# A change to a kernel

A Trainium2 kernel in raw Bass. Each change is traced through the code before it is run; then its result is given, and at the end why.

## The inputs

From the reference program:

~~~python
D_MODEL = 2048
BATCH = 1
SEQ = 512
DEPTH = 1
DEC_BATCH = 8
DEC_SEQ = 16
PAST_LEN = 512
CHUNK = 64
CONV_DIM = 1024
CONV_WIDTH = 31
DN_HEADS = 8
DN_DK = 128
DN_DV = 128
DN_KEY = DN_HEADS * DN_DK
DN_VAL = DN_HEADS * DN_DV
DN_CONV_WIDTH = 4
DN_CONV_CH = 2 * DN_KEY + DN_VAL
N_BRANCH = 2
PEER_HEADS = 8
PEER_QDIM = 256
PEER_HALF = PEER_QDIM // 2
N_KEYS = 128
N_EXPERTS = N_KEYS * N_KEYS
PEER_TOPK = 16
PEER_BLOCK = 64
EPS = 1e-6
IN_SPLITS = (2 * CONV_DIM, DN_CONV_CH, DN_HEADS, DN_HEADS, DN_VAL, N_BRANCH * D_MODEL)
IN_DIM = sum(IN_SPLITS)
kernel_name = 'streaming_conv_gdn_peer'
_drawn_inputs = setup_inputs
def setup_inputs(seed: int = 0) -> dict:
    key = jax.random.key(seed)
    ks = jax.random.split(key, 32)
    f32 = jnp.float32
    def nrm(k, shape, s):
        return jax.random.normal(k, shape, f32) * s
    L = DEPTH
    dt = jnp.exp(jax.random.uniform(ks[13], (L, DN_HEADS), f32, np.log(1e-3), np.log(1e-1)))
    return {
        'x_prompt': nrm(ks[0], (BATCH, SEQ, D_MODEL), 1.0),
        'x_sample': nrm(ks[1], (DEC_BATCH, DEC_SEQ, D_MODEL), 1.0),
        'state_conformer_conv': nrm(ks[2], (L, DEC_BATCH, CONV_WIDTH - 1, CONV_DIM), 0.5),
        'state_delta_conv': nrm(ks[3], (L, DEC_BATCH, DN_CONV_WIDTH - 1, DN_CONV_CH), 1.0),
        'state_delta': nrm(ks[4], (L, DEC_BATCH, DN_HEADS, DN_DK, DN_DV), 0.1),
        'norm_mix_g': 1.0 + nrm(ks[5], (L, D_MODEL), 0.02),
        'w_in': nrm(ks[6], (L, D_MODEL, IN_DIM), D_MODEL ** -0.5),
        'conv_dw_w': nrm(ks[7], (L, CONV_WIDTH, CONV_DIM), CONV_WIDTH ** -0.5),
        'conv_dw_b': nrm(ks[8], (L, CONV_DIM), 0.02),
        'conv_ln_g': 1.0 + nrm(ks[9], (L, CONV_DIM), 0.02),
        'conv_ln_b': nrm(ks[10], (L, CONV_DIM), 0.02),
        'conv_pw2': nrm(ks[11], (L, CONV_DIM, D_MODEL), CONV_DIM ** -0.5),
        'dn_conv_w': nrm(ks[12], (L, DN_CONV_WIDTH, DN_CONV_CH), DN_CONV_WIDTH ** -0.5),
        'dn_a_log': jnp.log(jax.random.uniform(ks[14], (L, DN_HEADS), f32, 1.0, 16.0)),
        'dn_dt_bias': dt + jnp.log(-jnp.expm1(-dt)),
        'dn_norm_g': 1.0 + nrm(ks[15], (L, DN_DV), 0.02),
        'dn_w_o': nrm(ks[16], (L, DN_VAL, D_MODEL), DN_VAL ** -0.5),
        'w_out': nrm(ks[17], (L, D_MODEL, D_MODEL), D_MODEL ** -0.5),
        'norm_ffn_g': 1.0 + nrm(ks[18], (L, D_MODEL), 0.02),
        'peer_w_q': nrm(ks[19], (L, D_MODEL, PEER_HEADS * PEER_QDIM), D_MODEL ** -0.5),
        'peer_sub_keys': nrm(ks[20], (L, PEER_HEADS, 2, N_KEYS, PEER_HALF), PEER_HALF ** -0.5),
        'peer_u': nrm(ks[21], (L, N_EXPERTS, D_MODEL), D_MODEL ** -0.5),
        'peer_v': nrm(ks[22], (L, N_EXPERTS, D_MODEL), 0.5),
        'norm_final_g': 1.0 + nrm(ks[23], (D_MODEL,), 0.02),
    }
def setup_inputs(seed=0):
    import zlib
    import numpy as np
    out = dict(_drawn_inputs(seed))
    spreads = {}
    factors = {'conv_ln_b': 8.201,
     'dn_norm_g': 9.749,
     'norm_final_g': 23.699,
     'conv_dw_b': 2.795,
     'conv_ln_g': 3.432,
     'norm_ffn_g': 2.727}
    for name, (base, spread) in spreads.items():
        noise = np.random.default_rng([zlib.crc32(name.encode()), seed]).standard_normal(out[name].shape)
        drawn = base * np.exp(spread * noise) if base else spread * noise
        out[name] = __import__('jax').numpy.asarray(drawn.astype(out[name].dtype))
    for name, factor in factors.items():
        out[name] = (out[name] * factor).astype(out[name].dtype)
    return out
~~~

## The kernel

This version passes the check below. Parts that the changes do not touch are left out, as marked.

~~~python
from contextlib import ExitStack
import concourse.bass as bass
from concourse import mybir
P = 128
D = 2048
NP_TOK = 512
NB, NT = 8, 16
T = NP_TOK + NB * NT
TILES = T // P
PT = NP_TOK // P
KD = D // P
CONV = 1024
# ... lines 13 to 17 left out
TOPK = 16
NK = 128
# ... lines 20 to 24 left out
OCW = 256
# ... lines 26 to 35 left out
for _n, _w in (("mix_g", KD), ("conv_w", NC * CW), ("conv_b", NC), ("ln_g", NC), ("ln_b", NC),
# ... lines 37 to 42 left out
KINDS = ("q", "k", "v", "gate", "glu")
QPAD = NP_TOK + DCW - 1 + NB * (NT + DCW - 1)
CPAD = NP_TOK + CW - 1 + NB * (NT + CW - 1)
QLEN = QPAD - (DCW - 1)
CLEN = CPAD - (CW - 1)
DT = 3
TD = DT * P
# ... lines 50 to 56 stand in the diff
GRP = SLOTS * GT // CHUNKS
GTOK = 48
SELW = (3 * DT + 2 * GT) * SLOTS
UW = 2 * UNIT
GB = 8
HT = T // 2
GLN, GTILE = 8, 6
NGU = H + 2 * KD
RAWMOVE = 2 * len(KINDS) * NC + 2 * GLN + 2
def build(nc, x_prompt, x_sample, consts, params, conv_prefix, dconv_prefix, state_in, w_ba, w_first, w_units,
          keys, ffn_g, final_g, peer_u, peer_v, u_units, v_units,
          y_prompt, y_sample, conv_new_p, dconv_new_p, state_new_p, conv_new_s, dconv_new_s, state_new_s):
    with ExitStack() as ctx:
        first = ctx.enter_context(ExitStack())
        def sb(name, shape, dt=F32):
            return first.enter_context(nc.sbuf_tensor(name, shape, dt))
        dram = {n: nc.dram_tensor(n, shape, F32, kind="Internal").ap() for n, shape in (
            ("gates_T", (2 * KD, P, T)), ("qkv_dram", (3, P, H * T)), ("conv_dram", (P, NC * T)),
            ("x1_spill", (P, TILES * D)), ("xg_spill", (P, GT, D)), ("gates_dram", (CHUNKS, TD // GTOK, P, ET * GTOK)))}
        gates_T, qkv_dram, conv_dram, x1_spill, xg_spill, gates_dram = (
            dram[n] for n in ("gates_T", "qkv_dram", "conv_dram", "x1_spill", "xg_spill", "gates_dram"))
        first_sems = []
        def sem(name):
            first_sems.append(first.enter_context(nc.semaphore(name)))
# ... lines 81 to 87 stand in the diff
            xhi, xlo = (later.enter_context(nc.sbuf_tensor(n, [P, KD, TD], F32R)) for n in ("xhi", "xlo"))
        CT, QT, VT, KT, XHI, XLO, TM = 0, 5120, 10240, 15360, 20480, 30720, 40960
        HW = 8 * P
        RING = 5
        with ExitStack() as later:
            later.enter_context(nc.sbuf_tensor("first_below_vt", [P, VT], F32))
            hi5, lo5 = (later.enter_context(nc.sbuf_tensor(n, [P, RING, HW], F32R)) for n in ("hi5", "lo5"))
            xhi1, xlo1 = (later.enter_context(nc.sbuf_tensor(n, [P, KD, T], F32R)) for n in ("xhi1", "xlo1"))
        with ExitStack() as later:
            later.enter_context(nc.sbuf_tensor("first_below_kt", [P, KT], F32))
            hi2, lo2 = (later.enter_context(nc.sbuf_tensor(n, [P, 2, HW], F32R)) for n in ("hi2", "lo2"))
        with ExitStack() as later:
            ohi, clo, olo, chi = (later.enter_context(nc.sbuf_tensor(n, [P, 8, T], F32R)) for n in ("ohi", "clo", "olo", "chi"))
        KEEP = 20480
        keep = ctx.enter_context(nc.sbuf_tensor("keep", [P, KEEP], F32))
        ps = [ctx.enter_context(nc.psum_tensor(f"ps{i}", [P, 1024], F32)) for i in range(4)]
# ... lines 104 to 169 left out
        CACC = [CPB + CPAD, CPB + 2 * CPAD]
# ... lines 171 to 178 left out
        evac["gate"] = sem("evac_gate")
# ... lines 180 to 183 left out
        prefix_done["c"], cstate_out = (ctx.enter_context(nc.semaphore(n)) for n in ("prefix_done_c", "cstate_out"))
# ... lines 185 to 232 left out
        def _(sp):
# ... lines 234 to 241 left out
            for t in range(TILES):
                src = x_prompt[t * P:(t + 1) * P, :] if t < PT else x_sample
                sp.dma_start(xin[:, t, :], src).then_inc(ld_x[t], 16)
                if t == 0:
                    sp.dma_start(cst[:], consts).then_inc(ld_par, 16)
                    sp.dma_start(par[:], params).then_inc(ld_par, 16)
# ... lines 248 to 352 left out
            sp.wait_ge(gate_st, 16 * 2 * KD)
            sp.wait_ge(out_done, 32)
        @block.tensor
        def _(pe):
# ... lines 357 to 431 left out
            pe.wait_ge(evac["gate"], NC)
# ... lines 433 to 449 left out
            def delta(t, streams, w, tot, gates):
# ... lines 451 to 461 left out
                for g in range(2):
                    pe.matmul(ps[1][:, g * 512:(g + 1) * 512], ones, at(SLOT[3] + g * 512, 512), start=True, stop=True).then_inc(dd["rows"], 1)
# ... lines 464 to 473 left out
                for g in range(2):
                    pe.matmul(ps[1][:, g * 512:(g + 1) * 512], ones, at(SLOT[8] + g * 512, 512), start=True, stop=True).then_inc(dd["rows"], 1)
# ... lines 476 to 575 left out
        def _(act):
# ... lines 577 to 765 left out
            def delta(t, streams, w, tot, s, hi):
# ... lines 767 to 781 left out
                def xc(l):
                    for g in range(2):
# ... lines 784 to 788 left out
                        act.activation(xb[:, 4 * g:4 * g + 4, :], ps8(1)[:, 4 * g:4 * g + 4, :], ACT.Copy).then_inc(dd["xc"], 1)
# ... lines 790 to 796 left out
                def dlc():
                    w(dd["dl"], tot(1, 1))
                    act.activation(atl, ps8(3), ACT.Copy).then_inc(dd["dlc"], 1)
# ... lines 800 to 887 left out
        def _(v):
# ... lines 889 to 910 left out
            def low_x(n):
# ... lines 912 to 914 left out
                v.tensor_tensor(xlo1[:, k8, cols], xraw[t % 2][:, k8, :], xhi1[:, k8, cols].bitcast(F32), ALU.subtract).then_inc(x_lo, 1)
            def low(n, place, wait):
                wait(hi_done, n + 1)
                v.tensor_tensor(lo_w(place), raw_w(place), hi_w(place).bitcast(F32), ALU.subtract).then_inc(lo_done, 1)
# ... lines 919 to 957 left out
            def iteration(c, wait, more):
# ... lines 959 to 999 left out
                wait(evac["gate"], c + 1)
# ... lines 1001 to 1034 left out
                a0, a1 = (at(o, CPAD) for o in CACC)
# ... lines 1036 to 1044 left out
            v.tensor_tensor(cT, cT, mean, ALU.subtract).then_inc(ln_cent, 1)
# ... lines 1046 to 1052 left out
            def delta(t, streams, w, tot, gsrc, bsrc, lk, cols):
# ... lines 1054 to 1089 left out
                for l in range(lev):
# ... lines 1091 to 1097 left out
                    for g in range(2):
                        hs = slice(4 * g, 4 * g + 4)
                        if l < lev - 1:
# ... lines 1101 to 1103 left out
                            v.tensor_tensor(tb[:, hs, :], tb[:, hs, :], ps8(2)[:, hs, :], ALU.subtract).then_inc(dd["t"], 1)
# ... lines 1105 to 1109 left out
                        v.tensor_tensor(ttb[:, hs, :], ttb[:, hs, :], ps8(3)[:, hs, :], ALU.subtract).then_inc(dd["tt"], 1)
# ... lines 1111 to 1118 left out
                v.tensor_tensor(vc, vc, tb, ALU.subtract).then_inc(dd["r2"], 1)
# ... lines 1120 to 1171 left out
        def _(pool):
            def low(n):
# ... lines 1174 to 1176 left out
                pool.tensor_tensor(lo_w(n), raw_w(n), hi_w(n).bitcast(F32), ALU.subtract).then_inc(lo_done, 1)
# ... lines 1178 to 1209 left out
        class Stage:
            def __init__(self, name):
                self.name, self.mem, self.sems = name, ctx.enter_context(ExitStack()), []
                self.pace = {e: self.sem(f"pace_{e}") for e in ("sp", "act", "pe", "dve", "pool")}
                self.run = ctx.enter_context(ExitStack())
            def sb(self, name, shape, dt=F32):
                return self.mem.enter_context(nc.sbuf_tensor(f"{self.name}_{name}", shape, dt))
            def sem(self, name):
                self.sems.append(self.mem.enter_context(nc.semaphore(f"{self.name}_{name}")))
# ... lines 1219 to 1245 left out
                        sp.sem_clear(s)
        clear_semaphores(first_sems)
        first.close()
        def piece(a, k):
# ... lines 1250 to 1256 stand in the diff
        ring = [at(KT + i * D, UW) for i in range(2)]
        nsm = st.sb("nsm", [P, 4, TILES])
        iota_i, iota16 = st.sb("iota_i", [P, TOPK], mybir.dt.int32), st.sb("iota16", [P, TOPK])
        with ExitStack() as early:
            mhi, mlo = (early.enter_context(nc.sbuf_tensor(f"d_{n}", [P, KD, T], F32R)) for n in ("mhi", "mlo"))
            whi, wlo = (early.enter_context(nc.sbuf_tensor(f"d_{n}", [P, 2, UW], F32R)) for n in ("whi", "wlo"))
        of, cz = oT, at(MRING - 2 * KD * T + 8 * T, 8, T)
        mraw = [at(MRING + r * HW, HW) for r in range(2)]
        gin, mrow = at(MRING + 2 * HW, 2, T), at(MRING + 2 * HW + 2 * T, T)
        x1 = at(CT, TILES, D)
        gain, junk = (at(VT + i * D, D) for i in range(2))
        spans = [[VT + D, KT], [KT + 2 * UW, KEEP], [D * DT, VT]]
# ... lines 1269 to 1284 left out
        gate, ex = area(TILES, TOPK), area(TILES, TOPK)
# ... lines 1286 to 1329 left out
        def _(sp, st=st):
# ... lines 1331 to 1334 left out
            def gates(n):
                for j in range(2):
                    sp.dma_start(gin[:, j, :], gates_T[bass.ds(n + j * KD, 1)].rearrange("a p n -> p (a n)")).then_inc(gin_ld, 16)
# ... lines 1338 to 1370 left out
            for t in range(TILES):
                sp.wait_ge(wo_add, TILES * (NOC - 1) + t + 1 + TILES)
                sp.dma_start(x1_spill[:, t * D:(t + 1) * D], x1[:, t, :]).then_inc(x1_out[t], 16)
# ... lines 1374 to 1383 left out
        def _(pe, st=st):
            def merge_half(m, n, r, j, pieces=None):
                slot = m % 2 if type(m) is int else j
# ... lines 1387 to 1487 left out
            def query(i, r, first):
# ... lines 1489 to 1498 left out
                query_rows(r, TCOLS, 0, KD, True).then_inc(q_mm, 1)
# ... lines 1500 to 1507 left out
            query_rows(0, TCOLS[1:], 0, KD, True).then_inc(q_mm, 1)
# ... lines 1509 to 1514 left out
        def _(act, st=st):
            def merged(n):
                st.count(act, "act", mg_out, n + 1)
                act.activation(mhi[:, bass.ds(n, 1), :].rearrange("p a t -> p (a t)"), mrow, ACT.Copy).then_inc(m_hi, 1)
            def weight(m, r):
# ... lines 1520 to 1523 left out
                act.activation(whi[:, r, :], ring[r], ACT.Copy).then_inc(w_hi, 1)
            def merge_weight(m, j, ld):
# ... lines 1526 to 1528 left out
                act.activation(wlo[:, j, 0:HW], mraw[j], ACT.Copy).then_inc(mw_hi, 1)
            def split(dst, src, i, s):
                act.activation(dst[:, 2 * i:2 * i + 2, :], src[:, 2 * i:2 * i + 2, :], ACT.Copy).then_inc(s, 1)
# ... lines 1532 to 1553 left out
            def square(t):
# ... lines 1555 to 1557 left out
                act.activation(nsm[:, 2, t:t + 1], nsm[:, 0, t:t + 1], ACT.Sqrt, bias=nsm[:, 1, 0:1], scale=1.0 / D).then_inc(n_root, 1)
            def high_rows(t):
                for half in range(2):
                    act.wait_ge(n_tr, 2 * t + half + 1)
                    act.activation(rows_of(mhi, t, half), ps8(TR_BANK[2 * t + half]), ACT.Copy).then_inc(n_hi, 1)
            def query_weight(j, r):
# ... lines 1564 to 1568 left out
                act.activation(whi[:, r, :], ring[r], ACT.Copy).then_inc(w_hi, 1)
# ... lines 1570 to 1585 left out
            def exponent(h):
                st.count(act, "act", sel_pre, h + 1)
                act.activation(ex.rearrange("p t k -> p (t k)"), gate.rearrange("p t k -> p (t k)"), ACT.Exp).then_inc(sel_exp, 1)
            def scored(i, r, more):
                j = 2 * i + r
                st.count(act, "act", q_mm, j + 1)
                act.activation(qh.rearrange("p (a b) -> p a b", a=2), halves(ps[r][:]), ACT.Copy).then_inc(q_evac, 1)
# ... lines 1593 to 1596 left out
                act.activation(sc[r].rearrange("p a b -> p (a b)"), ps[2 + r][:, 0:T], ACT.Copy).then_inc(s_evac, 1)
# ... lines 1598 to 1609 left out
        def _(v, st=st):
            v.memset(nsm[:, 0, :], 0.0).then_inc(eps_set, 1)
            v.memset(nsm[:, 1, :], EPS).then_inc(eps_set, 1)
            def split_low(lo, src, hi, i, s_hi, s_lo):
                v.wait_ge(s_hi, i + 1)
                part = slice(2 * i, 2 * i + 2)
                v.tensor_tensor(lo[:, part, :], src[:, part, :], hi[:, part, :].bitcast(F32), ALU.subtract).then_inc(s_lo, 1)
# ... lines 1617 to 1621 left out
            def merge(n, r, halves_done):
# ... lines 1623 to 1631 left out
                lo, hi = (w[:, bass.ds(n, 1), :].rearrange("p a t -> p (a t)") for w in (mlo, mhi))
                v.tensor_tensor(lo, mrow, hi.bitcast(F32), ALU.subtract).then_inc(m_lo, 1)
# ... lines 1634 to 1641 left out
            def add(oc, t):
                st.count(v, "dve", wo_mm, oc * TILES + t + 1)
                part = x1[:, t, bass.ds(oc * OCW, OCW)]
                v.tensor_tensor(part, part, oc_bank(t), ALU.add).then_inc(wo_add, 1)
# ... lines 1646 to 1655 left out
            def low_rows(t):
                for half in range(2):
                    v.wait_ge(n_hi, 2 * t + half + 1)
                    v.tensor_tensor(rows_of(mlo, t, half), ps8(TR_BANK[2 * t + half]), rows_of(mhi, t, half).bitcast(F32), ALU.subtract).then_inc(n_lo, 1)
# ... lines 1660 to 1669 left out
            v.memset(gate, 0.0).then_inc(sel_pre, 1)
# ... lines 1671 to 1726 left out
            def shifts():
                v.tensor_tensor(gate, stf, stf[:, :, 0:1].to_broadcast([P, TILES, TOPK]), ALU.subtract).then_inc(sel_pre, 1)
# ... lines 1729 to 1860 left out
            v.tensor_copy(xlo[:, 0:XC // 2, :], mlo[:, 0:XC // 2, 0:TD]).then_inc(selected, 1)
        @block.gpsimd
        def _(pool, st=st):
# ... lines 1864 to 1866 left out
            with pool.Fori(0, MN) as n:
                for j in range(2):
                    st.count(pool, "pool", mw_hi, n * 2 + (j + 1))
                    pool.tensor_tensor(wlo[:, j, HW:2 * HW], mraw[j], wlo[:, j, 0:HW].bitcast(F32), ALU.subtract).then_inc(mw_lo, 1)
            pool.wait_ge(half_mm, MH)
            with pool.Fori(0, EN // 2) as i:
                for r in range(2):
                    st.count(pool, "pool", w_hi, 2 * i + r + 1)
                    st.count(pool, "pool", w_done, 2 * i + r + 1)
                    pool.tensor_tensor(wlo[:, r, :], ring[r], whi[:, r, :].bitcast(F32), ALU.subtract).then_inc(w_lo, 1)
            with pool.Fori(0, QN // 2) as i:
                for r in range(2):
                    st.count(pool, "pool", w_hi, 2 * i + (EN + r + 1))
                    for part in range(4):
                        cols = slice(part * UW // 4, (part + 1) * UW // 4)
                        ins = pool.tensor_tensor(wlo[:, r, cols], ring[r][:, cols], whi[:, r, cols].bitcast(F32), ALU.subtract)
                    ins.then_inc(w_lo, 1)
        st.end()
        def sb2(name, shape, dt=F32):
            return ctx.enter_context(nc.sbuf_tensor(name, shape, dt))
# ... lines 1887 to 1894 stand in the diff
        chosen2 = sel[:, 0:3 * DT * SLOTS].rearrange("p (a s) -> p a s", s=SLOTS)
# ... lines 1896 to 1901 stand in the diff
            for d in dims:
                n *= d
            w = work[:, off:off + n]
# ... lines 1905 to 1907 left out
        ROWS, RAW = KD * TD, KD * TD + 4 * D
        accT = wk(0, KD, TD)
        urow = [wk(ROWS + i * D, D) for i in range(2)]
# ... lines 1911 to 1916 stand in the diff
        PRE = 4
        pre = [rows2[:, i * UNIT:(i + 1) * UNIT] for i in range(PRE)]
# ... lines 1919 to 1925 stand in the diff
        pace2 = {e: sem2(f"pace2_{e}") for e in ("sp", "act", "pe", "dve", "pool")}
        def wait_count(eng, name, s, v):
            eng.wait_ge(s, v)
            eng.sem_inc(pace2[name], 1)
# ... lines 1930 to 1937 left out
        gelu_done, a_done, v_add, zeroed = (sem2(n) for n in ("gelu_done", "a_done", "v_add", "zeroed"))
        a_mul, a_hi, vhi_done, vlo_done = (sem2(n) for n in ("a_mul", "a_hi", "vhi_done", "vlo_done"))
# ... lines 1940 to 1944 left out
        vlast, vl_ld, f_gain = vraw + uraw, [sem2(f"vl_ld{i}") for i in range(4)], sem2("f_gain")
        f_eps, f_tr, f_add, f_ld, f_ready, f_sq, f_root, f_rs, f_y, f_out = (
            sem2("f_" + n) for n in ("eps", "tr", "add", "ld", "ready", "sq", "root", "rs", "y", "out"))
        NBB = GTOK // GB
        NGG = TD // GTOK
# ... lines 1950 to 1953 left out
        HALVES = NGG // 2
        LAST = CHUNKS - 1
        def is_first(c):
            return type(c) is int and c == 1
# ... lines 1958 to 1975 left out
        FIN_ORDER = [DT, *range(DT), DT + 1]
        @block2.sync
        def _(sp):
# ... lines 1979 to 1983 left out
            def gate_load(c):
                sp.dma_start(gbuf[:], gates_dram[bass.ds(c, 1)].rearrange("a n j x -> j (a n) x")).then_inc(gt_ld, 16)
# ... lines 1986 to 1988 left out
            for n in range(NGG):
# ... lines 1990 to 1992 left out
                if n == HALVES:
                    sp.wait_ge(g_out[0], 16 * (HALVES // 2))
                sp.dma_start(gates_dram[:, n].rearrange("c j x -> j c x"), stage[n % 2].rearrange("p (c e) t -> p c (e t)", e=ET)).then_inc(g_out[n % 2], 16)
                if n == HALVES:
                    sp.wait_ge(g_out[1], 16 * (HALVES // 2))
                    sp.dma_start(gbuf[:, 0:HALVES, :], gates_dram[0, 0:HALVES].rearrange("n j x -> j n x")).then_inc(g0_ld, 16)
            def phase(c, par, ut, vt, has_u):
                if is_first(c):
# ... lines 2001 to 2004 left out
                    sp.wait_ge(a_mul, SPLIT)
# ... lines 2006 to 2009 left out
                    sp.dma_start(rows2[:, 0:GT * D], x1_spill[:, DT * D:]).then_inc(x1g_ld, 16)
                elif has_u:
                    for j in range(NU):
                        wait_count(sp, "sp", lo_done, c * NU + j + 1)
                        sp.dma_start(uraw[j % 2], u_units[bass.ds(c * NU + j, 1)].rearrange("a p n -> p (a n)")).then_inc(un_ld[j % 2], 16)
                        if j == 2:
                            wait_count(sp, "sp", a_mul, c * SPLIT)
# ... lines 2017 to 2020 left out
            sp.wait_ge(v_mm, LAST * KD + 2 * 5 + 4)
            sp.dma_start(fin_dense.rearrange("p t d -> p (t d)"), x1_spill[:, 0:DT * D]).then_inc(f_ld, 16)
# ... lines 2023 to 2028 left out
        def _(pe):
# ... lines 2030 to 2044 left out
            def first_table(n, r, tile, bank, quarters=range(4)):
                half = r
                out = ps[0][:, bank * 512:bank * 512 + TD]
                if 0 in quarters:
                    wait_count(pe, "pe", hi_done, n + 1)
                    if half == 0:
                        wait_count(pe, "pe", gelu_done, tile + 1)
                h3, l3 = (w[:, r, :].rearrange("p (k c) -> p k c", k=8) for w in (whi, wlo))
                for quarter in quarters:
                    for m in range(6 * quarter, 6 * quarter + 6):
# ... lines 2055 to 2057 left out
                        else:
# ... lines 2059 to 2061 left out
                            mmi = pe.matmul(out, l3[:, k, :], xhi[:, 8 * half + k, :], start=False, stop=half == 1 and k == 7)
                if 3 in quarters:
                    mmi.then_inc(unit_free, 1)
# ... lines 2065 to 2072 left out
            def phase(c, par, ut, vt, has_u):
                for j in range(NU):
                    if has_u:
                        first_table(c * NU + j, j % 2, c * ET + j // 2, j // 2 % 2)
                    w4 = (vraw[j % 2] if has_u else vlast[j % 4]).rearrange("p (d e c) -> p d e c", d=2, e=ET)
                    if has_u:
# ... lines 2079 to 2081 left out
                    for q in range(2):
                        d = 2 * j + q
                        out = ps[1 + (d % 4) // 2][:, (d % 2) * 512:(d % 2) * 512 + TD]
                        wait_count(pe, "pe", v_add, c * KD + (d + 1 - KD))
# ... lines 2086 to 2102 stand in the diff
            for t in range(DT):
                for half in range(2):
                    n = 2 * t + half
                    if n >= 4:
# ... lines 2107 to 2111 left out
        def _(act):
            act.sem_inc(g_evac, 2)
            act.sem_inc(gelu_done, 2)
# ... lines 2115 to 2121 left out
            def high_pre(m):
                act.wait_ge(pre_ld[m % PRE], 16 * (m // PRE) + 16)
                act.wait_ge(unit_free, m + 1)
                act.activation(whi[:, m % 2, :], pre[m % PRE], ACT.Copy).then_inc(hi_done, 1)
            def second_table(n, r):
                act.dma_start(vraw[r], v_units[bass.ds(n, 1)].rearrange("a p n -> p (a n)")).then_inc(vn_ld[r], 16)
# ... lines 2128 to 2130 left out
            for n in range(NGG):
                if n >= 2:
                    act.wait_ge(g_out[n % 2], 16 * (n // 2))
                if n >= HALVES + 2:
                    act.wait_ge(g_mul, n - HALVES - 1)
                for b in range(NBB):
# ... lines 2137 to 2143 left out
                    act.activation(stage[n % 2][:, :, b * GB:(b + 1) * GB],
                                   ps[2 + q % 2][:].rearrange("p (b i) -> p i b", b=GB), ACT.Copy).then_inc(g_evac, 1)
                    unit = q // 4 - 1
                    if q % 4 == 0 and 0 <= unit < NU:
                        if unit + 2 < NU:
                            high_pre(unit + 2)
# ... lines 2150 to 2156 stand in the diff
                wait_count(act, "act", un_ld[r], ld)
                wait_count(act, "act", unit_free, n + 1)
                act.activation(whi[:, r, :], uraw[r], ACT.Copy).then_inc(hi_done, 1)
            def gelu_tile(n, r):
                wait_count(act, "act", unit_free, n * 2 + 4)
                wait_count(act, "act", a_done, n + 1)
# ... lines 2163 to 2169 stand in the diff
                if last is None:
                    wait_count(act, "act", vn_ld[r], ld)
# ... lines 2172 to 2181 stand in the diff
                act.activation(act_w[:], hid[:], ACT.Gelu_apprx_tanh).then_inc(ggelu, 1)
            def root(i):
                act.wait_ge(f_ready, i + 1)
                act.activation(fin_junk, fin_rows(FIN_ORDER[i]), ACT.Square, accum_out=fin_small[:, 0, i:i + 1]).then_inc(f_sq, 1)
                act.wait_ge(f_sq, i + 1)
                act.activation(fin_small[:, 1, i:i + 1], fin_small[:, 0, i:i + 1], ACT.Sqrt, bias=fin_eps[:, 0:1], scale=1.0 / D).then_inc(f_root, 1)
            def phase(c, par, ut, vt, has_u):
                first = is_first(c)
                for j in range(NU):
                    if not has_u and j == 4:
# ... lines 2192 to 2204 left out
                    if has_u and not (j == NU - 1 and is_last(c)):
# ... lines 2206 to 2208 left out
                            high(c * NU + (j + 1), (j + 1) % 2, c * (8 * NU) + (16 * ((j + 1) // 2) + 16 - 16 * NU))
                    if j % 2 == 0 and (has_u if j else not first):
                        gelu_tile(c * ET + (j // 2 - 1), (j // 2 + 1) % 2)
                    if j == 0 and vt is not None:
# ... lines 2213 to 2221 stand in the diff
                root(i)
        @block2.vector
        def _(v):
            v.memset(fin_small[:], 0.0)
            v.memset(fin_eps[:], EPS).then_inc(f_eps, 1)
            v.wait_ge(sel_tr, 1)
            for a in range(3):
                v.tensor_copy(selT[:, a, :], ps[a // 2][:, (a % 2) * 512:(a % 2) * 512 + TD]).then_inc(sel_cp, 1)
            v.wait_ge(sel_cp, 3)
            v.sem_inc(a_done, 2)
            v.sem_inc(lo_done, 2)
            v.wait_ge(iota_ready, 2)
            iota_b = iota_k[:].unsqueeze(1).to_broadcast([P, GB, NK])
            def group(q, r):
                tok, early = bass.ds(q * GB, GB), bass.ds(q * GB, GB // 2)
                wait_count(v, "dve", g_mm, q + 1)
                v.tensor_tensor(oneh[r][1][:, 0:GB // 2, :], iota_b[:, 0:GB // 2, :],
                                selT[:, 0, early].unsqueeze(2).to_broadcast([P, GB // 2, NK]), ALU.is_equal).then_inc(oh_row, 1)
                v.tensor_tensor(oneh[r][0], iota_b, selT[:, 1, tok].unsqueeze(2).to_broadcast([P, GB, NK]), ALU.is_equal)
                for b in range(GB // 2, GB):
                    one = bass.ds(q * GB + b, 1)
                    ins = v.tensor_scalar(oneh[r][1][:, b, :], iota_k[:], selT[:, 0, one], selT[:, 2, one], ALU.is_equal, ALU.mult)
                ins.then_inc(oh_key, 1)
            def low_pre(n, slot, r):
# ... lines 2246 to 2252 stand in the diff
                for u in range(4):
                    for g in range(4):
                        group(i * 16 + (u * 4 + g), g % 2)
                        if g == 0:
                            low_pre(i * 4 + u, u, u % 2)
            q = 4 * NU
            for n in range(HALVES, NGG):
                end = min((n + 1) * NBB + (4 if n == HALVES else 2), NQ)
# ... lines 2261 to 2264 left out
                if n == HALVES:
                    v.wait_ge(gelu_done, ET + 2)
                if n < NGG - 1:
                    times_stage(n).then_inc(g_mul, 1)
# ... lines 2269 to 2275 stand in the diff
            v.wait_ge(a_mul, SPLIT)
# ... lines 2277 to 2283 stand in the diff
            v.sem_inc(gcoef, 1)
            v.wait_ge(xg_ld, 16)
# ... lines 2286 to 2304 stand in the diff
                src = ps[1 + (d % 4) // 2][:].rearrange("p (q t) -> p q t", q=2)[:, :, 0:TD]
                if first:
                    v.tensor_copy(accT[:, d:d + 2, :], src).then_inc(v_add, 2)
                else:
# ... lines 2309 to 2322 left out
            def result(i):
                rows = fin_rows(FIN_ORDER[i])
# ... lines 2325 to 2327 left out
                v.scalar_tensor_tensor(rows, rows, fin_small[:, 2, i:i + 1], fin_gain, ALU.mult, ALU.mult).then_inc(f_y, 1)
            def phase(c, par, ut, vt, has_u):
                first = is_first(c)
                for j in range(NU):
                    if not has_u and j == 0:
                        v.wait_ge(v_used, CHUNKS // GT * GRP + 2)
                        v.sem_inc(f_ready, 1)
                    if not has_u and j == NU - 1:
                        v.wait_ge(f_gain, 16)
                        result(0)
                    if has_u and not (j == NU - 1 and is_last(c)):
                        if first and j < NU - 1:
                            low_pre(NU + j + 1, (NU + j + 1) % PRE, (j + 1) % 2)
# ... lines 2341 to 2363 stand in the diff
                        add(c * KD + (2 * j - 2 - KD), (2 * j - 2) % KD, first)
                    if vt is not None:
                        gather_add(c, j, vt)
                if first:
                    v.memset(accT[:, KD - 2:KD, :], 0.0).then_inc(zeroed, 1)
                    v.wait_ge(zeroed, 1)
                    v.wait_ge(x1g_ld, 16)
                if not has_u:
                    add(c * KD - 2, KD - 2, False)
            phases(v, phase)
            def dense(t):
                for half in range(2):
                    v.wait_ge(f_tr, 2 * t + half + 1)
                    rows = fin_dense[:, t, half * 1024:(half + 1) * 1024]
                    v.tensor_tensor(rows, rows, ps[(2 * t + half) % 4][:], ALU.add).then_inc(f_add, 1)
# ... lines 2379 to 2401 left out
        def _(pool):
            pool.iota(iota_i2, pattern=[[1, NK]], base=0, channel_multiplier=0).then_inc(iota_ready, 1)
            pool.wait_ge(iota_ready, 1)
            pool.tensor_copy(iota_k[:], iota_i2).then_inc(iota_ready, 1)
            def index(dst, src, done):
                pool.tensor_copy(dst, gidx_all[:, src]).then_inc(done, 1)
            def rows(dst, table, cur, ld):
                pool.indirect_dma_start(out=dst, out_offset=None, in_=table,
                                        in_offset=bass.IndirectOffsetOnAxis(ap=cur, axis=0)).then_inc(ld, 16)
            QG = GRP // 2
            def phase(c, par, ut, vt, has_u):
                first = is_first(c)
                last = type(c) is int and c == CHUNKS
# ... lines 2415 to 2474 left out
    tp, to = tiles(a["conv_pw2"][0]), tiles(a["dn_w_o"][0])
# ... lines 2476 to 2526 left out
~~~

## The check

Each version is built for the chip and then run in the instruction-level simulator with its race detector on. The run must end, and the outputs must be finite and agree with the reference within bounds. A version can fail by a data race, a semaphore race, a deadlock, NaN or inf, wrong values, a read of memory that it has not written, or a refusal by the build. The simulator fills memory that was never written with NaN and refuses most reads of bytes that still belong to an earlier tile.

## Change 1, to the kernel above

~~~diff
--- before.py
+++ after.py
@@ -50,7 +50,7 @@
 GT = TILES - DT
 ET = 4
 CHUNKS = NK // ET
-SPLIT = 2
+SPLIT = 3
 WHOLE = ET - SPLIT
 UNIT = 8 * P
 NU = 2 * ET
@@ -81,7 +81,9 @@
             return first_sems[-1]
         with ExitStack() as later:
             later.enter_context(nc.sbuf_tensor("first_const", [P, P], F32))
-            alo = later.enter_context(nc.sbuf_tensor("alo", [P, 2 * SPLIT, TD], F32R))
+            alo0 = later.enter_context(nc.sbuf_tensor("alo0", [P, SPLIT, TD], F32R))
+            vhi1 = later.enter_context(nc.sbuf_tensor("vhi1", [P, SPLIT * P], F32R))
+            iota_k = later.enter_context(nc.sbuf_tensor("iota_k", [P, NK], F32))
         cst = ctx.enter_context(nc.sbuf_tensor("cst", [P, NCONST, P], F32))
         par = ctx.enter_context(nc.sbuf_tensor("par", [P, PW], F32))
         with ExitStack() as later:
@@ -1250,7 +1252,7 @@
             n = a.shape[1] // 4
             return a[:, k * n:(k + 1) * n, :]
         with ExitStack() as later:
-            vlo = later.enter_context(nc.sbuf_tensor("vlo", [P, 2, 2 * SPLIT * P], F32R))
+            alo1 = later.enter_context(nc.sbuf_tensor("alo1", [P, SPLIT, TD], F32R))
         sel = ctx.enter_context(nc.sbuf_tensor("sel", [P, SELW], F32))
         st = Stage("d")
         MN, EN, QN = KD, 2 * NOC, HP
@@ -1887,8 +1889,15 @@
         def sem2(name):
             return ctx.enter_context(nc.semaphore(name))
         whi, wlo = sb2("whi", [P, 2, UNIT], F32R), sb2("wlo", [P, 2, UNIT], F32R)
+        with ExitStack() as later:
+            later.enter_context(nc.sbuf_tensor("a_gap", [P, WHOLE, TD], F32))
+            a0 = later.enter_context(nc.sbuf_tensor("a0", [P, ET, TD], F32))
         aT = sb2("aT", [P, 2 * WHOLE, TD])
-        ahi, vhi = sb2("ahi", [P, 2 * SPLIT, TD], F32R), sb2("vhi", [P, 2, 2 * SPLIT * P], F32R)
+        ahi_all, vhi0 = sb2("ahi", [P, 2 * SPLIT, TD], F32R), sb2("vhi", [P, 3, SPLIT * P], F32R)
+        aT = [aT[:, (1 - i) * WHOLE:(2 - i) * WHOLE, :] for i in range(2)]
+        ahi = [ahi_all[:, (1 - i) * SPLIT:(2 - i) * SPLIT, :] for i in range(2)]
+        alo = [alo0, alo1]
+        vhi = [[vhi0[:, 0, :], vhi0[:, 1, :]], [vhi0[:, 2, :], vhi1[:]]]
         rows2 = keep[:, 2 * KD * TD:2 * KD * TD + 2 * GT * D]
         x1g = rows2[:, 0:GT * D].rearrange("p (t d) -> p t d", t=GT)
         xg = rows2[:, GT * D:2 * GT * D].rearrange("p (t d) -> p t d", t=GT)
@@ -1896,6 +1905,8 @@
         gidx2 = sel[:, 3 * DT * SLOTS:(3 * DT + GT) * SLOTS].rearrange("p (a s) -> p a s", s=SLOTS).bitcast(U32)
         ggate2 = sel[:, (3 * DT + GT) * SLOTS:].rearrange("p (a s) -> p a s", s=SLOTS)
         gbuf, hbuf = sb2("gbuf", [P, TD // GTOK, ET * GTOK]), sb2("hbuf", [P, 2, TD])
+        with ExitStack() as later:
+            workr = later.enter_context(nc.sbuf_tensor("workr", [P, KD * TD + 4 * D + 4 * UNIT], F32R))
         work = sb2("work", [P, KD * TD + 4 * D + 4 * UNIT])
         def wk(off, *dims):
             n = 1
@@ -1911,6 +1922,7 @@
         vrow = [wk(ROWS + (2 + i) * D, D) for i in range(2)]
         uraw = [wk(RAW + i * UNIT, UNIT) for i in range(2)]
         vraw = [wk(RAW + (2 + i) * UNIT, UNIT) for i in range(2)]
+        vlo = [workr[:, RAW + i * UNIT:RAW + (i + 1) * UNIT].rearrange("p (d e c) -> p d e c", d=2, e=ET)[:, :, WHOLE:, :] for i in (2, 3, 0, 1)]
         stage = [wk(0, NK, GTOK), wk(ROWS + D, NK, GTOK)]
         oneh = [[wk(RAW + (2 * (1 - i) + q) * GB * NK, GB, NK) for q in range(2)] for i in range(2)]
         selT = wk(ROWS, 3, TD)
@@ -1919,7 +1931,7 @@
         fin_dense = keep[:, 0:DT * D].rearrange("p (t d) -> p t d", t=DT)
         fin_gain, fin_junk = keep[:, DT * D:(DT + 1) * D], keep[:, (DT + 1) * D:(DT + 2) * D]
         fin_eps = sb2("fin_eps", [P, 1])
-        iota_i2, iota_k = hbuf[:, 0, 0:NK].bitcast(mybir.dt.int32), sb2("iota_k", [P, NK])
+        iota_i2 = hbuf[:, 0, 0:NK].bitcast(mybir.dt.int32)
         cur_u, cur_v = sb2("cur_u", [P, 2, GRP // 2], U32), sb2("cur_v", [P, 2, GRP // 2], U32)
         hid, act_w, act_w2 = (sb2(n, [P, GRP]) for n in ("hid", "act_w", "act_w2"))
         fin_small = sb2("fin_small", [P, 3, TILES])
@@ -2086,17 +2098,17 @@
                         for e in range(WHOLE):
                             if d == 0:
                                 wait_count(pe, "pe", a_done, c * ET + (e + 3 - ET))
-                            pe.matmul(out, w4[:, q, e, :], aT[:, (1 - par) * WHOLE + e, :], start=e == 0, stop=False)
-                        if q == 0:
-                            wait_count(pe, "pe", vlo_done, c * NU + (j + 1 - NU))
+                            pe.matmul(out, w4[:, q, e, :], aT[1 - par][:, e, :], start=e == 0, stop=False)
+                        wait_count(pe, "pe", vlo_done, c * (2 * NU) + (2 * j + q + 1 - 2 * NU))
                         for e in range(SPLIT):
                             if d == 0:
                                 wait_count(pe, "pe", a_done, c * ET + (WHOLE + e + 3 - ET))
-                            vh, vl = (w[:, j % 2, (q * SPLIT + e) * P:(q * SPLIT + e + 1) * P] for w in (vhi, vlo))
-                            at_e = (1 - par) * SPLIT + e
-                            pe.matmul(out, vh, ahi[:, at_e, :], start=False, stop=False)
-                            pe.matmul(out, vh, alo[:, at_e, :], start=False, stop=False)
-                            mmi = pe.matmul(out, vl, ahi[:, at_e, :], start=False, stop=e == SPLIT - 1)
+                            vh = vhi[j % 2][q][:, e * P:(e + 1) * P]
+                            vl = vlo[j % 2 if has_u else j % 4][:, q, e, :]
+                            a_h, a_l = ahi[1 - par][:, e, :], alo[1 - par][:, e, :]
+                            pe.matmul(out, vh, a_h, start=False, stop=False)
+                            pe.matmul(out, vh, a_l, start=False, stop=False)
+                            mmi = pe.matmul(out, vl, a_h, start=False, stop=e == SPLIT - 1)
                         mmi.then_inc(v_mm, 1)
             phases(pe, phase)
             pe.wait_ge(v_add, CHUNKS * KD + 4)
@@ -2150,7 +2162,7 @@
                         if unit % 2:
                             e = unit // 2
                             act.wait_ge(unit_free, 2 * e + 4)
-                            act.activation(aT[:, e, :], ps[0][:, e % 2 * 512:e % 2 * 512 + TD], ACT.Gelu_apprx_tanh).then_inc(gelu_done, 1)
+                            act.activation(a0[:, e, :], ps[0][:, e % 2 * 512:e % 2 * 512 + TD], ACT.Gelu_apprx_tanh).then_inc(gelu_done, 1)
                     if q == 4 * NU + 3:
                         high_pre(NU)
             def high(n, r, ld):
@@ -2163,7 +2175,7 @@
                 act.activation(hbuf[:, r, :], ps[0][:, r * 512:r * 512 + TD], ACT.Gelu_apprx_tanh).then_inc(gelu_done, 1)
             for e in range(SPLIT):
                 act.wait_ge(a_mul, SPLIT)
-                act.activation(ahi[:, e, :], aT[:, WHOLE + e, :], ACT.Copy).then_inc(a_hi, 1)
+                act.activation(ahi[0][:, e, :], a0[:, WHOLE + e, :], ACT.Copy).then_inc(a_hi, 1)
             def last_table(j):
                 act.dma_start(vlast[j % 4], v_units[LAST * NU + j]).then_inc(vl_ld[j % 4], 16)
             def high_v(n, r, ld, last=None):
@@ -2172,10 +2184,11 @@
                 else:
                     act.wait_ge(vl_ld[last % 4], 16 * (last // 4) + 16)
                 raw = (vraw[r] if last is None else vlast[last % 4]).rearrange("p (d e c) -> p d e c", d=2, e=ET)[:, :, WHOLE:, :]
-                act.activation(vhi[:, r, :].rearrange("p (d e c) -> p d e c", d=2, e=SPLIT), raw, ACT.Copy).then_inc(vhi_done, 1)
-            def high_a(n, r, slot):
+                for d in range(2):
+                    act.activation(vhi[r][d].rearrange("p (e c) -> p e c", e=SPLIT), raw[:, d], ACT.Copy).then_inc(vhi_done, 1)
+            def high_a(n, e, par):
                 wait_count(act, "act", a_mul, n + 1)
-                act.activation(ahi[:, slot, :], hbuf[:, r, :], ACT.Copy).then_inc(a_hi, 1)
+                act.activation(ahi[par][:, e - WHOLE, :], hbuf[:, e % 2, :], ACT.Copy).then_inc(a_hi, 1)
             def gather_gelu(c):
                 wait_count(act, "act", u_used, c * GRP + (2 - GRP))
                 wait_count(act, "act", gcoef, c - 1)
@@ -2213,9 +2226,10 @@
                         gather_gelu(c)
                     high_v(c * NU + (j - NU), j % 2, c * (8 * NU) + (16 * (j // 2) + 16 - 8 * NU), None if has_u else j)
                     if j == 0 and not first:
-                        high_a(c * SPLIT - 1, 1, (1 - par) * SPLIT + 1)
-                    if j == NU - 1 and has_u:
-                        high_a(c * SPLIT, 0, par * SPLIT)
+                        high_a(c * SPLIT - 1, ET - 1, 1 - par)
+                    if j % 2 and j >= 2 * WHOLE + 3 and has_u:
+                        e = (j - 3) // 2
+                        high_a(c * SPLIT + (e - WHOLE), e, par)
             phases(act, phase)
             gather_gelu(CHUNKS + 1)
             for i in range(1, TILES):
@@ -2246,7 +2260,7 @@
                 wait_count(v, "dve", hi_done, n + 1)
                 v.tensor_tensor(wlo[:, r, :], pre[slot], whi[:, r, :].bitcast(F32), ALU.subtract).then_inc(lo_done, 1)
             def times_stage(n):
-                part = aT[:, 0:ET, n * GTOK:(n + 1) * GTOK]
+                part = a0[:, 0:ET, n * GTOK:(n + 1) * GTOK]
                 v.wait_ge(g_evac, (n + 1) * NBB + 2)
                 return v.tensor_tensor(part, part, stage[n % 2][:, 0:ET, :], ALU.mult)
             with v.Fori(0, NU // 4) as i:
@@ -2269,7 +2283,7 @@
                 if n == HALVES + 1:
                     low_pre(NU, NU % PRE, 0)
                 if n == HALVES + 2:
-                    early = aT[:, 0:ET, 0:HALVES * GTOK].rearrange("p e (n t) -> p n e t", n=HALVES)
+                    early = a0[:, 0:ET, 0:HALVES * GTOK].rearrange("p e (n t) -> p n e t", n=HALVES)
                     v.wait_ge(g0_ld, 16)
                     v.tensor_tensor(early, early, gbuf[:, 0:HALVES, :].rearrange("p n (e t) -> p n e t", e=ET), ALU.mult)
             times_stage(NGG - 1).then_inc(a_mul, SPLIT)
@@ -2277,7 +2291,7 @@
             v.sem_inc(a_done, WHOLE)
             for e in range(SPLIT):
                 v.wait_ge(a_hi, e + 1)
-                v.tensor_tensor(alo[:, e, :], aT[:, WHOLE + e, :], ahi[:, e, :].bitcast(F32), ALU.subtract).then_inc(a_done, 1)
+                v.tensor_tensor(alo[0][:, e, :], a0[:, WHOLE + e, :], ahi[0][:, e, :].bitcast(F32), ALU.subtract).then_inc(a_done, 1)
             v.sem_inc(v_add, 4)
             v.sem_inc(u_used, 2)
             v.sem_inc(v_used, 2)
@@ -2286,19 +2300,21 @@
             def low(n, r):
                 wait_count(v, "dve", hi_done, n + 1)
                 v.tensor_tensor(wlo[:, r, :], uraw[r], whi[:, r, :].bitcast(F32), ALU.subtract).then_inc(lo_done, 1)
-            def gate(n, e, slot, ld):
+            def gate(n, e, par, ld):
                 wait_count(v, "dve", gelu_done, n + 3)
                 wait_count(v, "dve", gt_ld, ld)
-                rows, out = (a.rearrange("p (n t) -> p n t", t=GTOK) for a in (hbuf[:, e % 2, :], hbuf[:, e % 2, :] if slot is None else aT[:, slot, :]))
-                v.tensor_tensor(out, rows, gbuf[:, :, e * GTOK:(e + 1) * GTOK], ALU.mult).then_inc(a_mul if slot is None else a_done, 1)
-            def low_a(n, r, slot):
+                rows, out = (a.rearrange("p (n t) -> p n t", t=GTOK) for a in (hbuf[:, e % 2, :], aT[par][:, e, :] if e < WHOLE else hbuf[:, e % 2, :]))
+                v.tensor_tensor(out, rows, gbuf[:, :, e * GTOK:(e + 1) * GTOK], ALU.mult).then_inc(a_done if e < WHOLE else a_mul, 1)
+            def low_a(n, e, par):
                 wait_count(v, "dve", a_hi, n + 1)
-                v.tensor_tensor(alo[:, slot, :], hbuf[:, r, :], ahi[:, slot, :].bitcast(F32), ALU.subtract).then_inc(a_done, 1)
+                v.tensor_tensor(alo[par][:, e - WHOLE, :], hbuf[:, e % 2, :], ahi[par][:, e - WHOLE, :].bitcast(F32), ALU.subtract).then_inc(a_done, 1)
             def low_v(n, r, last=None):
-                wait_count(v, "dve", vhi_done, n + 1)
-                raw = (vraw[r] if last is None else vlast[last % 4]).rearrange("p (d e c) -> p d e c", d=2, e=ET)[:, :, WHOLE:, :]
-                hi, lo = (w[:, r, :].rearrange("p (d e c) -> p d e c", d=2, e=SPLIT) for w in (vhi, vlo))
-                v.tensor_tensor(lo, raw, hi.bitcast(F32), ALU.subtract).then_inc(vlo_done, 1)
+                slot = r if last is None else last % 4
+                raw = vlast[slot].rearrange("p (d e c) -> p d e c", d=2, e=ET)[:, :, WHOLE:, :]
+                for d in range(2):
+                    wait_count(v, "dve", vhi_done, n * 2 + (d + 1))
+                    hi = vhi[r][d].rearrange("p (e c) -> p e c", e=SPLIT)
+                    v.tensor_tensor(vlo[slot][:, d], raw[:, d], hi.bitcast(F32), ALU.subtract).then_inc(vlo_done, 1)
             def add(n, d, first):
                 wait_count(v, "dve", v_mm, n + 6)
                 wait_count(v, "dve", v_add, n + 1)
@@ -2341,23 +2357,24 @@
                         else:
                             low(c * NU + (j + 1), (j + 1) % 2)
                     if j == 0 and not first:
-                        gate(c * ET - 1, ET - 1, None, c * 16 - 16)
+                        gate(c * ET - 1, ET - 1, 1 - par, c * 16 - 16)
                     if j == 0 and vt is not None:
                         gather_coef(c)
                     if j and j % 2 == 0 and has_u:
                         e = j // 2 - 1
                         if e == 0:
                             wait_count(v, "dve", v_mm, c * KD + (4 - KD))
-                        gate(c * ET + e, e, par * WHOLE + e if e < WHOLE else None, c * 16)
+                        gate(c * ET + e, e, par, c * 16)
                     wait_count(v, "dve", u_ld[j % 2], c * (8 * GRP) + (16 * (j // 2) + 16 - 8 * GRP))
                     row = urow[0 if first and j < 3 else j % 2]
                     v.tensor_tensor_reduce(out=row, in0=row, in1=xg[:, ut, :], scale=1.0, scalar=0.0, op0=ALU.mult,
                                            op1=ALU.add, accum_out=hid[:, j:j + 1]).then_inc(u_used, 1)
                     low_v(c * NU + (j - NU), j % 2, None if has_u else j)
                     if j == 0 and not first:
-                        low_a(c * SPLIT - 1, 1, (1 - par) * SPLIT + 1)
-                    if j == NU - 1 and has_u:
-                        low_a(c * SPLIT, 0, par * SPLIT)
+                        low_a(c * SPLIT - 1, ET - 1, 1 - par)
+                    if j % 2 and j >= 2 * WHOLE + 3 and has_u:
+                        e = (j - 3) // 2
+                        low_a(c * SPLIT + (e - WHOLE), e, par)
                     if first and j == 1:
                         v.wait_ge(g_out[0], 16 * (NGG // 2))
                     if j or not first:
~~~

### Trace

1. Hunks in order.
   - `SPLIT` 2→3, so `WHOLE` is 1.
   - `alo` becomes `alo0` (3·384), with `vhi1` (384) and `iota_k` (128) behind it over cst/par.
   - `alo1` replaces `vlo` over `sel`.
   - `a0` is an overlay; `aT`, `ahi`, `alo`, `vhi` become lists.
   - `workr` is an F32R alias of `work`; `vlo` lies in it.
   - `iota_k` leaves its own allocation.
   - PE: new list indices and `vlo_done` per q.
   - ACT: initial gelu goes to `a0`, `ahi[0]`; `high_v` is split per d; `high_a(n, e, par)` is called at j=5, 7 and 0.
   - DVE: `times_stage` on `a0`, `alo[0]`, `gate`, `low_a`, in-place `low_v`.

2. Space. Old: aT 4·384 + ahi 4·384 + vhi 1024 + iota_k 128 = 4224 floats. New: 768 + 2304 + 1152 = 4224. The persistent total does not move. The overlays are released at once and lie below later allocations: `a0` ends at unit 5 of the 8 that aT and ahi span, and `workr` has the size of `work`.

3. Does `alo1` reach live parts of `sel`? SLOTS is 128, from 8 heads of 16. `chosen2` is 3·3·128 = 1152 floats, and `alo1` is 3·384 = 1152. It ends exactly where `gidx2` starts. Its first write is in phase 1, after `sel_tr` and `sel_cp`. Closed.

4. The cst/par overlay. The old one ended at float 128+1536 = 1664 from the base of cst; the new one ends at 128+1152+384+128 = 1792. `first_const` still protects constant 0. `keep` follows par, so cst plus par must hold 1792 floats. NCONST and PW are on lines left out, and only 128 floats are added. The printed lines cannot decide this. `iota_k` is written at the start of block2, after the stage ended with `st.end()`; the old `alo` already forbade late reads of most of that range.

5. Overlay of `a0`, in units of 384 floats. The base is aT: `aT[1]` = unit 0, `aT[0]` = unit 1, `ahi[1]` = units 2-4, `ahi[0]` = units 5-7. `a0` = units 1-4, so `a0[:,0]` is `aT[0]`, which phase 1 reads with 1-par = 0 if par is 1 there. `a0[:,1:4]` is split into `ahi[0]` and `alo[0]`, which are disjoint from it. Who overwrites units 2-4? ACT's `high_a` with par=1 at j=5, behind `a_mul`. That count comes from a DVE gate queued after the three `alo[0]` subtractions, and the Trainium skill (PSUM page) calls the VectorE queue strict FIFO. ACT's own reads of `a0` are earlier on its queue, and the DVE subtractions also waited on `a_hi` from them. Closed.

6. `a_mul` counts. The start adds SPLIT = 3. In phase c, gates with e≥1 come at j=4 (e=1), j=6 (e=2) and the next j=0 (e=3). Phase 1: `high_a` at j=5 waits for 3+0+1 = 4, the e=1 gate; at j=7 it waits for 5; at phase 2's j=0 n = 5 and it waits for 6. At phase 31: 94, 95, then 96. `a_hi` follows the same numbering from 3. SP's reload of `gbuf` waits for c·3, the e=3 gate of chunk c-1.

7. `a_done` counts. Start: 2 + 1 + 3 = 6. Chunk c adds one each at gate e=0 (j=2), `low_a` e=1 (j=5), e=2 (j=7) and e=3 (next j=0). Tile n therefore brings the count to n+3. PE in phase 1 waits for 3 for the whole tile and 4, 5, 6 for the split ones: right. In phase 2 the last wait is 10 = tile 7 + 3.

8. Is `hbuf` overwritten early, now that e=1 also stays there? Gelu of tile 3 writes `hbuf[1]` at the next j=0 and waits `a_done >= n+1`, which is tile 1's `low_a` at j=5. Tile 2 into `hbuf[0]` at j=6 waits for tile 0's gate. The next chunk's tile 0 waits for tile 2's `low_a` at j=7, and its tile 1 for tile 3's at j=0. Every reader precedes the writer.

9. Reuse of `ahi[par]`, `alo[par]`, `aT[par]`, read by PE in phase c-1. DVE's e=0 gate waits `v_mm` for c·KD+4-KD. PE's starting offset is left out, but even with offset 0 this is d=3 of phase c, beyond phase c-1. ACT's write at j=5 follows `a_mul` from a later gate. Closed.

10. In-place `vlo`. `vlo` order (2,3,0,1) maps to vraw[0], vraw[1], uraw[0], uraw[1], the order of `vlast`. PE takes j%2 or j%4, and DVE's slot agrees. For d=0 DVE writes floats 128-511 of the unit, for d=1 640-1023. PE's raw reads are 0-127 and 512-639: no overlap. ACT's read of each d is finished by `vhi_done >= 2n+d+1`. Output and input of the subtraction are the same addresses in the same order. The reload of the slot had to wait for PE's `v_mm` already because of the raw reads, and PE now also waits for each `vlo_done`, so the DVE write is behind that count too.

11. `vlo_done` counts: PE waits 16c+2j+q+1-16. Phase 1: 1, 2, …, 16, matching two increments per j; the last phase (c=32) runs from 497 to 512. `vhi_done` has two increments per call. Other waiters on these two would stand on lines left out; none is printed.

12. `vhi` reuse: slot j%2 as before. In the chunk phases `vn_ld` comes from a load that follows PE's use of that slot. In the last phase the ordering lies on unprinted lines, with the same obligation per r as before. The four pieces vhi0[0], [1], [2] and vhi1 are distinct.

13. Could the new waits deadlock? ACT at j=5 waits for DVE's gate at j=4, which needs ACT's gelu of tile 1 at j=4 and `gt_ld`. DVE's `low_a` at j=5 needs ACT's `high_a` of j=5, and ACT's preceding `high` and `high_v` need nothing from DVE beyond its earlier units. PE's d=0 needs `low_a` e=3 at DVE j=0, which ACT serves at its own j=0. At DVE j=2 the `v_mm` wait needs `low_v` up to j=1, already issued. No cycle.

14. Legality and values. `raw[:, d]` is [P,3,128] and matches the rearranged `vhi[r][d]`. The F32R operands `vlo`, `vhi`, `ahi`, `alo` are all written under F32R names by ACT or DVE. Each PSUM group starts with e=0 `start=True` and ends at e=2 `stop=True`: 1+9 matmuls. Product terms hi·hi, hi·lo and lo·hi are kept for three experts instead of two, dropping only lo·lo.

15. Weighing. The riskiest new access is the in-place write of `vlo` into `vraw`, closed by `wait_count(v, "dve", vhi_done, n * 2 + (d + 1))` and disjoint raw columns. What remains is the end of the cst/par overlay at 1792 floats, undecidable from the printed lines. The counts and the exact space balance point to a version that should pass.

Verdict before the run: it passes the check (chance of passing: 79 in 100).

### Result

The version read memory that it had not written, or went out of bounds.

~~~text
RuntimeError: Attempt to read data for sbuf tensor aT (id: 50) accessed memory that's potentially conflicting with
  - a0 (line 1894, 
~~~

## Trying a fix

The message, cut after "line 1894", says that a read through `aT` met bytes that belong to `a0`. In 384-float units from the base of `aT`, `a_gap` takes unit 0 and `a0` units 1-4, while the new list puts `aT[0]` on unit 1. The start writes expert 0 only as `a0[:, 0, :]`, by gelu and `times_stage`. Phase 1 then multiplies by `aT[1 - par][:, e, :]`, which with par 1 is `aT[0]`. Its address and value are right, its owner is `a0`; step 5 compared addresses and ordering only. A repair must read these bytes under their writer's name. The PE line is the one place; the other start consumers, `ahi[0]` and `alo[0]`, already read `a0`, and `vlo`'s columns are reloaded through `work` before `work` reads them.

~~~diff
--- before.py
+++ after.py
@@ -2099,5 +2099,6 @@
                             if d == 0:
                                 wait_count(pe, "pe", a_done, c * ET + (e + 3 - ET))
-                            pe.matmul(out, w4[:, q, e, :], aT[1 - par][:, e, :], start=e == 0, stop=False)
+                            a_w = a0 if is_first(c) else aT[1 - par]
+                            pe.matmul(out, w4[:, q, e, :], a_w[:, e, :], start=e == 0, stop=False)
                         wait_count(pe, "pe", vlo_done, c * (2 * NU) + (2 * j + q + 1 - 2 * NU))
                         for e in range(SPLIT):
~~~

Phase 1 now reads expert 0 under `a0`, at the same address and dtype; phase 2's gate rewrites unit 1 as `aT[0]` before phase 3 reads it. `ahi[1]` takes units 2-4 during phase 1, but `WHOLE` is 1, so PE touches only unit 1 of `a0`. No count or space total moves. The risks are a fault hidden behind this one, likely in the cst/par overlay or the in-place `vlo`, and `is_first` relying on an integer 1, as the Vector phase already does. Chance of passing: 80 in 100.

The patched version passed the check.

The run confirms that this read was the fault the check met, and shows no second one; the patched version was not run on a chip. The patch only quiets the check: the matmul reads the same bytes behind the same waits, and nothing of the change is given up.

Corrections: the `early` multiply also writes `a0`; in phase 1 `ahi[1]` fills units 2 and 3, unit 4 following at phase 2's j=0. Start writers storing expert 0 through `aT[0]` could serve instead. That `par` is 1 in phase 1 stands on lines left out; the message fits it, since `aT[1]` lies outside `a0`.

## Why change 1 failed

The rule comes from the stated check: the simulator refuses most reads through one tensor's name while the bytes are held by another tensor's writes, whatever the address and the ordering.

Before the change one name served: the initial gelu, the start multiplies and this matmul all used `aT`, so there was nothing to mismatch. The split operands stay safe after it, since `ahi[0]` and `alo[0]` are written and read under their own names.

The `a_done` wait already orders the read. By the code's layout only the checker objects: a chip would read the intended floats (not run).

The trace in hindsight. Step 5 went wrong. It wrote that "`a0[:,0]` is `aT[0]`, which phase 1 reads", so it had both names for one unit, and then asked only "Who overwrites units 2-4?" It took equal bytes for a valid read and did not ask under which name unit 1 was last written. The one `aT` write in phase 1, `gate(c * ET + e, e, par, c * 16)` with `e < WHOLE`, goes to the other half.

Step 14 checked written names for `vlo`, `vhi`, `ahi` and `alo`, and passed over the F32 operand `aT`. Step 15 then ranked the in-place `vlo` write as the riskiest access, although its data is both written and read through `workr`.

Step 9 has its "even with offset 0" the wrong way round: a larger starting count makes the `v_mm` wait weaker, not stronger. The `n + 6` in `add`, which waits for two groups, points to a start of 4 (the line is left out); the gate's wait then ends exactly at the last group of phase c-1, so the conclusion holds.

The semaphore counts of steps 6, 7 and 11 recount correctly. The doubt about the end of the cst/par overlay in step 4 was no fault that the check met: the patched version keeps that layout and passes.

To carry over. When a change adds an overlay tensor over an existing one, list for each range the name of its last writer and the name used by each read before the next write; this simulator refuses most reads with such a mismatch even if address, dtype and ordering are all right.
